# A change to a kernel

A Trainium2 kernel in Tile. Each change is traced through the code before it is run; then its result is given, and at the end why.

## The inputs

From the reference program:

~~~python
D_MODEL = 1024
BATCH = 1
SEQ = 512
DEPTH = 2
N_MIXERS = 2
SB_HEADS = 16
SB_HEAD_DIM = D_MODEL // SB_HEADS
SB_BLOCK = 128
RET_HEADS = 4
RET_QK_DIM = D_MODEL // RET_HEADS
RET_V_DIM = 2 * D_MODEL // RET_HEADS
RET_CHUNK = 128
ROPE_BASE = 10000.0
MLP_HIDDEN = 4 * D_MODEL
RMS_EPS = 1e-6
GN_EPS = 1e-6
N_SB_LAYERS = (DEPTH + N_MIXERS - 1) // N_MIXERS
N_RET_LAYERS = DEPTH // N_MIXERS
F32 = jnp.float32
DEPTH_2 = 1
CHUNK = 64
EPS = 1e-6
ATT_HEADS = 8
ATT_KV_HEADS = 2
ATT_HEAD_DIM = 64
IDX_HEADS = 8
IDX_HEAD_DIM = 64
TOPK_MAX = 256
Q_BLOCK = 128
MLSTM_HEADS = 4
MLSTM_QK_DIM = 64
MLSTM_V_DIM = 128
CONV_WIDTH = 4
MIX_A = ATT_HEADS * ATT_HEAD_DIM
MIX_B = MLSTM_HEADS * MLSTM_V_DIM
D_FF = 2816
D_IN = sum(SPLIT_WIDTHS)
_drawn_inputs = setup_inputs
def setup_inputs(seed=0):
    out = dict(first_inputs(seed))
    for name, value in second_inputs(seed + 1).items():
        if name != "x":
            out[name + "_2"] = value
    return out
def setup_inputs(seed=0):
    import zlib
    import numpy as np
    out = dict(_drawn_inputs(seed))
    spreads = {}
    factors = {'ffn1_norm_2': 5.055,
     'mix_norm_2': 3.714,
     'q_norm_2': 27.159,
     'k_norm_2': 27.619,
     'idx_k_norm_2': 26.335,
     'conv_b_2': 5.229,
     'b_i_2': 200.0,
     'b_f_2': 39.256,
     'm_head_norm_2': 47.407,
     'ffn2_norm_2': 21.759}
    for name, (base, spread) in spreads.items():
        noise = np.random.default_rng([zlib.crc32(name.encode()), seed]).standard_normal(out[name].shape)
        drawn = base * np.exp(spread * noise) if base else spread * noise
        out[name] = __import__('jax').numpy.asarray(drawn.astype(out[name].dtype))
    for name, factor in factors.items():
        out[name] = (out[name] * factor).astype(out[name].dtype)
    return out
~~~

## The kernel

This version passes the check below. Parts that the changes do not touch are left out, as marked.

~~~python
import math
import numpy as np
import concourse.bass as bass
from concourse import mybir
F32 = mybir.dt.float32
F32R = mybir.dt.float32r
I32 = mybir.dt.int32
BF16 = mybir.dt.bfloat16
AF = mybir.ActivationFunctionType
ALU = mybir.AluOpType
AX = mybir.AxisListType
S = 512
D = 1024
KT = 8
EPS = 1e-6
TOPK = min(256, S // 4)
# ... lines 17 to 25 stand in the diff
N2 = 10
ZB = 1
V1 = 4
OL = 1
FR = 0.5
PVD = 3
HL = 6
# ... lines 33 to 38 left out
ZT = 1
S1 = 16
S2 = 18
GAS = 1
C0 = 2
G1 = 2
FIRST = [(0, 512), (512, 1024), (1024, 2048)]
# ... lines 46 to 52 stand in the diff
    "C": [(3, 256, 0, 256), (2, 256, 256, 512)],
    "B": [(1, 128, 0, 384)],
    "A": [(0, 0, 0, 512)],
}
WIDTH = {"A": 512, "B": 384, "C": 512}
FRONT = {"A": 0, "B": 0, "C": 128}
class Pair:
    def __init__(self, hi, lo):
        self.hi, self.lo = hi, lo
# ... lines 62 to 64 left out
class Builder:
    def __init__(self, tc, d, out, pools):
# ... lines 67 to 77 left out
        self.whi = {}
        self.wraw = set()
        self.ready = {}
        self.uid = 0
        self.stop_at = None
    def h(self, dt=F32, p=128, n=512):
        return self.hp.tile([p, n], dt, name="h", tag="h")
# ... lines 85 to 88 left out
    def ps(self, tag, p=128, n=512):
        return self.pp.tile([p, n], F32, name="ps_" + tag, tag=tag, bufs={"m": 3, "z": 4, "o": 1}[tag])
    def const(self, name, shape, dt=F32):
        return self.cp.tile(shape, dt, name=name, tag=name)
    def mm3(self, ps, lhs, rhs, first, last, skip=False):
        mm = self.nc.tensor.matmul
        mm(ps, lhs.hi, rhs.lo, start=first, stop=False, skip_group_check=skip)
        mm(ps, lhs.lo, rhs.hi, start=False, stop=False, skip_group_check=skip)
        mm(ps, lhs.hi, rhs.hi, start=False, stop=last, skip_group_check=skip)
    def mm2(self, ps, stack, rhs, first, last):
        mm = self.nc.tensor.matmul
        mm(ps, stack, rhs.lo, start=first, stop=False)
        mm(ps, stack, rhs.hi, start=False, stop=last)
    def stack(self, f, scale=None):
        nc = self.nc
        out = []
        for b in range(2):
            t = self.h(F32R)
            a = slice(64 * b, 64 * b + 64)
            o = slice(64 - 64 * b, 128 - 64 * b)
            if scale is None:
                nc.scalar.activation(t[a], f[a], AF.Copy)
                nc.vector.tensor_tensor(t[o], f[a], t[a].bitcast(F32), ALU.subtract)
            else:
                nc.scalar.activation(t[a], f[a], AF.Copy, scale=scale[a])
# ... lines 114 to 116 left out
    def doubled(self, f):
        nc = self.nc
        out = []
        for b in range(2):
            t, lo = self.h(F32R), self.h(F32R)
            a = slice(64 * b, 64 * b + 64)
            o = slice(64 - 64 * b, 128 - 64 * b)
            nc.gpsimd.memset(lo[o].bitcast(F32), 0.0)
            nc.scalar.activation(t[a], f[a], AF.Copy)
# ... lines 126 to 129 left out
    def split(self, x):
        p = self.hpair(n=x.shape[-1])
        self.nc.scalar.activation(p.hi, x, AF.Copy)
# ... lines 133 to 147 left out
    def load_ahead(self, upto):
        while self.raw_at < min(upto, len(self.seq)):
            name, i = self.seq[self.raw_at]
            src = self.d[name]
            t = self.wp.tile([128, src.shape[2]], F32, name="raw", tag="raw", bufs=RAWS)
# ... lines 153 to 168 left out
    def prep(self, ahead=AHEAD):
# ... lines 170 to 173 left out
        wait = sum(1 if v[3] is None else 2 for v in self.subs[self.pos:self.prep_at])
        if wait >= (WAHEAD if w is None and ahead > 1 else 2 * ahead):
            return False
        self.load_ahead(k + RAWS)
        if w is None:
# ... lines 179 to 184 left out
            self.ready[self.prep_at] = Pair(hi, lo)
# ... lines 186 to 188 left out
        hi = self.wp.tile([128, w], F32R, name="whi", tag="whi", bufs=HALVES)
        lo = self.wp.tile([128, w], F32R, name="wlo", tag="wlo", bufs=HALVES)
        for a, b in FIRST[:-1] if self.prep_at == 0 else [(0, w)]:
            nc.scalar.activation(hi[:, a:b], r[:, a:b], AF.Copy)
            nc.vector.tensor_tensor(lo[:, a:b], r[:, a:b], hi[:, a:b].bitcast(F32), ALU.subtract)
        self.ready[self.prep_at] = Pair(hi, lo)
        self.prep_at += 1
        return True
    def w_src(self, n):
        name, k, x, _ = self.subs[n]
        key = WOPS[x][0]
        if key[0] == "S":
# ... lines 201 to 203 left out
    def w_sum(self, n):
        if n >= len(self.subs) or self.subs[n][3] is not None:
            return
        _, k, x, _ = self.subs[n]
# ... lines 208 to 213 left out
    def w_hi(self, n):
        if n >= len(self.subs) or self.subs[n][3] is not None or n in self.whi:
# ... lines 216 to 218 left out
        t = self.wp.tile([128, 1024], F32R, name=tag, tag=tag, bufs=HALVES)
        self.nc.scalar.activation(t[:, 0:512], src, AF.Copy)
        self.whi[n] = (t[:, 0:512], t[:, 512:1024], src)
    def next(self, name):
        assert self.subs[self.pos][0] == name, (self.subs[self.pos], name)
        while self.prep_at <= self.pos:
            self.prep(1)
# ... lines 226 to 234 stand in the diff
            yield
        self.last = ps
    def w_banks(self, any512):
        out = [self.ps("z") for _ in range(4)]
        for b in out[2:]:
            self.nc.tensor.matmul(b, self.onesr, any512, start=True, stop=True)
        return out
    def w_operands(self, X, T, lift):
        ve, sc = self.nc.vector, self.nc.scalar
        lo, hi = slice(0, 256), slice(256, 512)
        for i in range(4):
            y1, y2 = lift(2 * i), lift(2 * i + 1)
            yield
            q1, q2 = self.h(), self.h()
            ve.tensor_tensor(q1[:, lo], y1[:, lo], y1[:, hi], ALU.subtract)
            ve.scalar_tensor_tensor(q2[:, lo], q1[:, lo], -1.0, y2[:, hi], ALU.mult, ALU.subtract)
            ve.scalar_tensor_tensor(q1[:, hi], q2[:, lo], -1.0, y2[:, lo], ALU.mult, ALU.subtract)
            ve.tensor_tensor(q2[:, hi], y2[:, hi], y1[:, hi], ALU.subtract)
            yield
            p1, p2 = self.hpair(), self.hpair()
            sc.activation(p1.hi, q1, AF.Copy)
            sc.activation(p2.hi, q2, AF.Copy)
            yield
            ve.tensor_tensor(p1.lo, q1, p1.hi.bitcast(F32), ALU.subtract)
            ve.tensor_tensor(p2.lo, q2, p2.hi.bitcast(F32), ALU.subtract)
            a, b = X[2 * i], X[2 * i + 1]
            T.append({"b11": a[:, lo], "b21": b[:, lo], "b22": b[:, hi], "t1": p1[:, lo], "t4": p1[:, hi],
                      "t2": p2[:, lo], "t3": p2[:, hi]})
            yield
    def w_unit(self, name, T, banks, done):
        nc = self.nc
        n = slice(0, 256)
        a, p, b, c = [t[:, n] for t in banks]
        s = self.h()
        s5, s3 = s[:, n], s[:, 256:512]
        def before(x):
            if x == 1:
                nc.scalar.activation(b, a, AF.Copy)
            elif x == 2:
                nc.scalar.activation(s5, p, AF.Copy)
            elif x == 3:
                nc.scalar.activation(c, b, AF.Copy)
            elif x == 4:
                done[0](a)
            elif x == 5:
                nc.scalar.activation(s3, c, AF.Copy)
            elif x == 6:
                done[1](b, s5)
                done[2](p, s3)
        for x, (dst, (_, y)) in enumerate(zip((a, p, b, a, c, b, c), WOPS)):
            w = self.next(name)
            before(x)
            for k in range(4):
                self.mm3(dst, w[:, k * 128:(k + 1) * 128], T[k][y], x < 2 and k == 0, k == 3, skip=True)
                if k == 1:
                    self.prep()
# ... lines 291 to 298 stand in the diff
                for k in range(2):
                    x = X[2 * s + k][:, tt * 128:(tt + 1) * 128]
                    self.mm3(pss[tt], x, w[:, k * 512:(k + 1) * 512], s == 0 and k == 0, s == 3 and k == 1)
                    yield
                if s == 3:
                    done(tt, pss[tt])
    def g_tokens_turn(self, name, X, done):
        w = [self.next(name) for _ in range(4)]
        for tts in ((0, 1), (2, 3)):
            pss = {tt: self.ps("m") for tt in tts}
            for s in range(4):
                for tt in tts:
                    for k in range(2 * s, 2 * s + 2):
                        self.mm3(pss[tt], X[k][:, tt * 128:(tt + 1) * 128], w[s][:, k % 2 * 512:k % 2 * 512 + 512], k == 0, k == 7)
                        yield
            for tt in tts:
                done(tt, pss[tt])
    def later(self, f, *a, lag=None):
        due = self.n + (LAG if lag is None else lag)
        i = len(self.pend)
        while i and self.pend[i - 1][0] > due:
            i -= 1
        self.pend.insert(i, (due, f, a))
    def atom(self):
        self.n += 1
        while self.pend and self.pend[0][0] <= self.n:
            _, f, a = self.pend.pop(0)
# ... lines 326 to 328 left out
    def flush(self):
        while self.pend:
            _, f, a = self.pend.pop(0)
            f(*a)
    def weave(self, main, chains=()):
        n = 0
        for _ in main:
            n += 1
            self.atom()
            for c in chains:
                if n % c[1] == 0:
                    next(c[0], None)
    def rsqrt_col(self, v):
# ... lines 342 to 347 left out
        for _ in range(3):
# ... lines 349 to 352 left out
    def spread(self, ps, cols, p=128):
        for tt in range(4):
            self.nc.tensor.matmul(ps[:p, tt * 128:(tt + 1) * 128], cols(tt), self.ident, start=tt == 0, stop=tt == 3)
    def rows_of(self, ps, src, rhs, n=1, at=0, step=None, first=True, last=True):
        step = step or n
        for tt in range(4):
            c = at + tt * step
            self.nc.tensor.matmul(ps[:, c:c + n], src[:, tt * 128:(tt + 1) * 128], rhs,
                                  start=first and tt == 0, stop=last and tt == 3, skip_group_check=True)
    def sumsq(self, box, m, x, scale=1.0):
# ... lines 363 to 365 left out
        if m == 0:
            box[0], box[1:] = t, []
            return
        box.append(t)
        while len(box) > (1 if m == KT - 1 else 2):
            nc.vector.tensor_tensor(box[0], box[0], box.pop(1), ALU.add)
    def mean_sq(self, box):
        ps = self.ps("o")
        self.rows_of(ps, box[0], self.ones[:, 0:1])
        return ps[:, 0:4]
    def rstd_col(self, box):
        v = self.col()
        self.nc.vector.tensor_scalar(v, self.mean_sq(box), 1.0 / D, EPS, ALU.mult, ALU.add)
        return self.rsqrt_col(v)
    def bcast(self, rcol):
        ps = self.ps("o")
        self.spread(ps, lambda tt: rcol[:, tt:tt + 1].to_broadcast([128, 128]))
        b = self.h()
        self.nc.scalar.activation(b, ps, AF.Copy)
        return b
    def norm_soon(self, st, box, n1=N1, n2=N2):
        def one():
            st["rcol"] = self.rstd_col(box)
        def two():
            st["R"] = self.bcast(st["rcol"])
        self.later(one, lag=n1)
        self.later(two, lag=n2)
    def gain_in(self, x, g):
        nc = self.nc
        p = self.hpair()
        nc.scalar.activation(p.hi, x, AF.Copy, scale=g)
        nc.vector.scalar_tensor_tensor(p.lo, x, g, p.hi.bitcast(F32), ALU.mult, ALU.subtract)
        return p
    def lifted(self, x, g):
        y = self.h()
        self.nc.scalar.activation(y, x, AF.Copy, scale=g)
        return y
# ... lines 403 to 431 left out
    def g(self, name, k, p0=0, p1=128):
        c = GAINS[name] + k
        return self.gains[p0:p1, c:c + 1]
    def mlp(self, layer, hh, X, box, nxt):
        nc = self.nc
        st = {}
        self.norm_soon(st, box)
        U = {}
# ... lines 440 to 444 left out
        def pair_done(m):
            lo, hi = slice(0, 256), slice(256, 512)
            y, z = self.h(), self.h()
            def d11(c11):
                nc.scalar.activation(y[:, lo], c11, AF.Relu)
            def d12(p, q):
                nc.vector.tensor_tensor(y[:, hi], p, q, ALU.add)
                nc.vector.scalar_tensor_tensor(y, y, 0.0, y, ALU.max, ALU.mult)
            def d22(p, q):
                nc.vector.tensor_tensor(z[:, hi], p, q, ALU.add)
            def d21(c21):
                nc.scalar.activation(z[:, lo], c21, AF.Relu, scale=-1.0)
                nc.scalar.activation(z[:, hi], z[:, hi], AF.Relu, scale=-1.0)
                nc.scalar.activation(z, z, AF.Square)
                U[m] = self.split(y)
                U[m + 1] = self.split(z)
            return d11, d12, d22, d21
        def down_done(grp, m, ps):
            if "R2" not in st:
                st["R2"] = self.h()
                nc.vector.tensor_tensor(st["R2"], st["R"], st["R"], ALU.mult)
            t = self.h()
            nc.vector.tensor_tensor(t, ps, st["R2"], ALU.mult)
            nc.vector.tensor_tensor(hh[m], hh[m], t, ALU.add)
            if grp == 3:
                nxt(m)
        T = []
        ops = self.w_operands(X, T, lambda k: self.lifted(hh[k], self.g(f"mlp{layer}", k)))
        banks = self.w_banks(X[0].hi)
        def main():
            for grp in range(4):
                for m in range(0, 8, 2):
                    if grp == 0 and m < 2 * GC:
                        for x in range(2):
                            yield from self.g_unit(f"up{layer}", X[::2] + X[1::2])
                            self.later(up_done, m + x, self.last)
                        if m == 2 * GC - 2:
                            for _ in ops:
                                pass
                    else:
                        yield from self.w_unit(f"up{layer}", T, banks, pair_done(m))
                self.flush()
                W = [U[m] for m in range(8)]
# ... lines 488 to 492 left out
    def sb(self, nxt):
        nc = self.nc
        nc.scalar.preload_act_table_set("natural_log_exp_and_others")
        X = []
        box = [None]
# ... lines 498 to 506 left out
        hh = [None] * KT
        st = {}
# ... lines 509 to 512 left out
        def v_done(hf):
            def done(tt, ps):
                vs = [self.h(F32R) for _ in range(2)]
                def ev():
                    self.stack_values(vs, ps, st["rcol"][:, tt:tt + 1])
                self.later(ev)
                V[tt, hf] = vs
            return done
        def qk(i):
            for w in range(2):
                yield from self.g_unit("sbqk", X)
                ps = self.last
                box = {}
                def ev(ps=ps, w=w, box=box):
                    f = self.h()
                    nc.vector.scalar_tensor_tensor(f, ps, 0.125 if w == 0 else 1.0, st["R"], ALU.mult, ALU.mult)
                    Q[i, w] = self.doubled(f) if w == 0 else self.stack(f)
                self.later(ev)
        def oproj2(q):
            def ev(m, ps):
                nc.vector.tensor_tensor(hh[m], hh[m], ps, ALU.add)
                if q == 1:
                    nxt(m, hh[m])
            for m in range(8):
                if m % 4 == 0:
                    w = self.next("sbp")
                yield from self.g_unit("sbp", [O[4 + 2 * q + k] for k in range(2)], w[:, (m % 4) * 256:(m % 4) * 256 + 256])
                self.later(ev, m, self.last, lag=OL)
        def oproj(half):
            for m2 in range(4):
                w = self.next("sbo")
                for x in range(2):
                    m = 2 * m2 + x
                    yield from self.g_unit("sbo", [O[4 * half + k] for k in range(4)], w[:, x * 512:(x + 1) * 512])
                    ps = self.last
                    def ev(m=m, ps=ps):
                        nc.vector.tensor_tensor(hh[m], hh[m], ps, ALU.add)
                    self.later(ev, lag=OL)
        self.weave(self.g_tokens("sbv", X, v_done(0)))
        self.weave(qk(0))
        self.flush()
        def filler():
            for i in range(1, 8):
                yield from qk(i)
                if i == V1:
                    yield from self.g_tokens_turn("sbv", X, v_done(1))
            for m in range(KT):
                hh[m] = self.h()
                nc.sync.dma_start(out=hh[m], in_=self.d["xT"][m])
            while not all(isinstance(O.get(k), Pair) for k in range(4)):
                yield "wait"
            yield from oproj(0)
            while not all(isinstance(O.get(k), Pair) for k in (4, 5)):
                yield "wait"
            yield from oproj2(0)
# ... lines 568 to 571 left out
        def pump(n):
            for _ in range(n):
# ... lines 574 to 582 left out
        for i in range(NT + 2 + DEPTH + PVD):
            if i < NT:
                h, ch = order[i]
                while (h // 2, 1) not in Q:
# ... lines 587 to 609 left out
        self.weave(oproj2(1))
        self.flush()
        return hh
# ... lines 613 to 620 left out
    def sb_l1(self, Z, L, hc, i):
        nc = self.nc
        c = slice(FRONT[hc[1]], WIDTH[hc[1]])
# ... lines 624 to 628 left out
    def sb_l2(self, Z, L, hc, i):
        nc = self.nc
        c = slice(FRONT[hc[1]], WIDTH[hc[1]])
# ... lines 632 to 642 left out
    def sb_tri(self, Z, L, A, hc, i):
# ... lines 644 to 660 left out
        c = slice(FRONT[ch], w)
        nc.scalar.activation(e[:, c], z[:, c], AF.Exp)
        nc.scalar.activation(p.hi[:, c], e[:, c], AF.Copy)
        A[hc] = (e, p)
    def sb_alo(self, A, hc):
        e, p = A[hc]
        c = slice(FRONT[hc[1]], WIDTH[hc[1]])
        self.nc.vector.tensor_tensor(p.lo[:, c], e[:, c], p.hi[:, c].bitcast(F32), ALU.subtract)
        A[hc] = p
    def sb_pv(self, V, A, O, head):
        nc = self.nc
        ps = self.ps("m" if ZB else "o")
# ... lines 673 to 680 left out
        def ev():
            t = self.h()
            nc.scalar.activation(t[0:64], ps[64:128], AF.Copy)
# ... lines 684 to 686 left out
        self.later(ev)
    def stack_values(self, vs, ps, scale):
        nc = self.nc
        for x in range(2):
            src = ps[:, x * 256:(x + 1) * 256].rearrange("p (h c) -> p h c", c=64)
            v = vs[x].rearrange("p (h c) -> p h c", c=128)
            nc.scalar.activation(v[:, :, 0:64], src, AF.Copy, scale=scale)
            nc.vector.scalar_tensor_tensor(v[:, :, 64:128], src, scale, v[:, :, 0:64].bitcast(F32), ALU.mult, ALU.subtract)
    def mm_values(self, ps, v, a, first, last):
        mm = self.nc.tensor.matmul
        mm(ps, v, a.lo, start=first, stop=False)
        mm(ps, v, a.hi, start=False, stop=last)
    def keep(self, e, ch):
        for j, t0, c0, c1 in CHUNKS[ch]:
# ... lines 701 to 708 stand in the diff
        nc.sync.dma_start(out=cs, in_=self.d["rot"][0])
        nc.sync.dma_start(out=sn, in_=self.d["rot"][1])
        def tables():
            nc.vector.tensor_tensor(cs, cs, st["R"], ALU.mult)
# ... lines 713 to 726 stand in the diff
                    f, s, m = self.h(), self.col(1), self.col(1)
                    nc.scalar.activation(f, ps, AF.Copy, scale=st["rcol"][:, tt:tt + 1], accum_out=s)
                    nc.vector.tensor_scalar(m, s, -1.0 / 512, None, ALU.mult)
                    p = V[h, tt] = self.hpair()
                    nc.scalar.activation(p.hi, f, AF.Identity, bias=m)
# ... lines 732 to 741 stand in the diff
                nxt(m)
        def scores(h):
            q, k = Q[h, 0], Q[h, 1]
            dec = self.h()
# ... lines 746 to 752 stand in the diff
                                 c0 == 0 and x == 0, c1 == w and x == 1)
                yield
                e = self.h()
                for j, t0, c0, c1 in CHUNKS[ch]:
                    skip = j * 128 - t0
                    if skip:
                        nc.gpsimd.memset(e[:, c0:c0 + skip], 0.0)
                    nc.vector.tensor_tensor(e[:, c0 + skip:c1], z[:, c0 + skip:c1], dec[:, 0:c1 - c0 - skip], ALU.mult)
                SC[ch] = self.split(e[:, :w])
                yield
# ... lines 763 to 769 stand in the diff
                    yield
                t = self.h()
                nc.scalar.activation(t, ps, AF.Square)
                sq.append(t)
                nc.vector.tensor_tensor(G[h, et], ps, G[h, et], ALU.mult)
            for x in range(1, 4):
# ... lines 776 to 784 left out
            rs = self.ps("o")
            self.spread(rs, lambda tt: r[:, tt:tt + 1].to_broadcast([128, 128]))
            for et in range(4):
                nc.vector.tensor_tensor(G[h, et], G[h, et], rs, ALU.mult)
                Y[h, et] = self.split(G[h, et])
            yield
# ... lines 791 to 819 stand in the diff
            self.weave(proj(h), [c])
            self.flush()
            drain(c)
# ... lines 823 to 828 stand in the diff
        self.weave(out(1))
        self.flush()
    def ffn(self, which, hh, X, st, nxt, lift, after=lambda: None):
        nc = self.nc
        U = {}
        def up_done(i, pg, pu):
            z = self.h()
            nc.vector.tensor_tensor(z, pg, st["R"], ALU.mult)
            nc.scalar.activation(z, z, AF.Silu)
            nc.vector.tensor_tensor(z, pu, z, ALU.mult)
            U[i] = self.split(z)
        def pair_done(i):
            lo, hi = slice(0, 256), slice(256, 512)
            R = st["R"]
            z, u = self.h(), self.h()
            def d11(c11):
                nc.vector.tensor_tensor(z[:, lo], c11, R[:, lo], ALU.mult)
            def d12(p, q):
                nc.vector.tensor_tensor(z[:, hi], p, q, ALU.add)
                nc.vector.tensor_tensor(z[:, hi], z[:, hi], R[:, hi], ALU.mult)
                nc.scalar.activation(z, z, AF.Silu)
            def d22(p, q):
                nc.vector.tensor_tensor(u[:, hi], p, q, ALU.add)
            def d21(c21):
                nc.vector.scalar_tensor_tensor(u[:, lo], c21, -1.0, z[:, lo], ALU.mult, ALU.mult)
                nc.vector.scalar_tensor_tensor(u[:, hi], u[:, hi], -1.0, z[:, hi], ALU.mult, ALU.mult)
                U[i] = self.split(u)
            return d11, d12, d22, d21
        def down_add(m, ps, c):
            t = self.h()
            nc.vector.scalar_tensor_tensor(t[:, c], ps[:, c], 0.5, st["R"][:, c], ALU.mult, ALU.mult)
            nc.vector.tensor_tensor(hh[m][:, c], hh[m][:, c], t[:, c], ALU.add)
        def down_done(last, m, ps):
            down_add(m, ps, slice(0, 512))
            if last:
                nxt(m)
        T = []
        ops = self.w_operands(X, T, lift)
        banks = self.w_banks(X[0].hi)
        def main():
            for gi, grp in enumerate((range(0, 8), range(8, 16), range(16, 22))):
                for i in grp:
                    if i < GC:
                        yield from self.g_unit(f"gu{which}", X[::2] + X[1::2])
                        pg = self.last
                        yield from self.g_unit(f"gu{which}", X[::2] + X[1::2])
                        self.later(up_done, i, pg, self.last)
                        if i == GC - 1:
                            for _ in ops:
                                pass
                            after()
                    else:
                        yield from self.w_unit(f"gu{which}", T, banks, pair_done(i))
                self.flush()
                W = [U[i] for i in grp]
                tail = gi == 2 and which == 2
                for m in range(7 if tail else 8):
                    yield from self.g_unit(f"fd{which}" if gi < 2 else f"fe{which}", W)
                    self.later(down_done, gi == 2, m, self.last)
                if tail:
                    w = self.next(f"fe{which}")
                    for a, b in ((0, 256), (256, 512)):
                        ps = self.ps("m")
                        for k in range(6):
                            self.mm3(ps[:, a:b], w[:, k * 128:(k + 1) * 128], [x[:, a:b] for x in W][k], k == 0, k == 5)
                            yield
                        down_add(7, ps, slice(a, b))
                        nc.sync.dma_start(out=self.out[7][:, a:b], in_=hh[7][:, a:b])
        self.weave(main(), [[ops, WT]])
        self.flush()
    def head_norm(self, x, gcol, done, p=128):
# ... lines 900 to 903 left out
        def columns():
# ... lines 905 to 911 left out
            self.later(scaled, w, lag=HL)
        def scaled(w):
# ... lines 914 to 917 left out
            done(y)
        self.later(columns, lag=3)
    def transpose_to(self, ps, x):
        self.nc.tensor.transpose(ps, x, self.ident[:x.shape[0], :x.shape[0]])
    def mixer(self, hh, X, box, nxt):
# ... lines 923 to 930 left out
        st = {}
        self.norm_soon(st, box)
# ... lines 933 to 935 left out
        def small_done(i, ps):
            R = st["R"]
            nc.vector.tensor_tensor(ikx[:64], ps[:64], R[:64], ALU.mult)
            nc.vector.tensor_tensor(gw[0:32], ps[64:96], R[64:96], ALU.mult)
            nc.vector.tensor_tensor(fgx[0:4], ps[96:100], R[96:100], ALU.mult)
            self.head_norm(ikx, self.g("idxk", 0, 0, 64), ik_done, p=64)
            self.later(lambda: late.__setitem__("iw", self.topk_weights(gw)), lag=4)
        def ik_done(ikn):
            for b0 in (0, 64):
                nc.scalar.activation(IK.hi[b0:b0 + 64], ikn[:64], AF.Copy)
                nc.vector.tensor_tensor(IK.lo[b0:b0 + 64], ikn[:64], IK.hi[0:64].bitcast(F32), ALU.subtract)
            late["ik"] = True
        def scaled(ps):
            f = self.h()
            nc.vector.tensor_tensor(f, ps, st["R"], ALU.mult)
            return f
        def units(name, n, done):
            for i in range(n):
                yield from self.g_unit(name, X)
                self.later(done, i, self.last)
        IQ = {}
        def first():
            yield from units("small", 1, small_done)
            yield from units("iq", 4, lambda i, ps: IQ.__setitem__(i, self.stack(scaled(ps))))
        self.weave(first())
# ... lines 961 to 974 left out
        def mqk():
            w = self.next("mqk")
            for h in range(4):
# ... lines 978 to 980 left out
                def ev(ps=ps, h=h):
                    a = slice(64 * (h % 2), 64 * (h % 2) + 64)
                    o = slice(64 - 64 * (h % 2), 128 - 64 * (h % 2))
                    hi, lo = self.h(F32R), self.h(F32R)
                    nc.gpsimd.memset(lo[a].bitcast(F32), 0.0)
                    nc.scalar.activation(hi[a], ps[a], AF.Copy, scale=0.0625)
                    nc.scalar.activation(hi[o], ps[a], AF.Copy, scale=0.0625)
# ... lines 988 to 990 left out
                    nc.scalar.activation(k[o], ps[o], AF.Copy, scale=0.5)
                    nc.vector.scalar_tensor_tensor(k[a], ps[o], 0.5, k[o].bitcast(F32), ALU.mult, ALU.subtract)
                    MK[h] = k
                self.later(ev)
        def mv_done(tt, ps):
            p = self.hpair()
            def ev():
                rc = st["rcol"][:, tt:tt + 1]
                nc.scalar.activation(p.hi, ps, AF.Copy, scale=rc)
                nc.vector.scalar_tensor_tensor(p.lo, ps, rc, p.hi.bitcast(F32), ALU.mult, ALU.subtract)
            self.later(ev)
# ... lines 1002 to 1004 left out
        self.weave(units("mx", 4, mx_done), [choose, gate])
        choose[1] = C1
        self.weave(self.g_tokens("mv", X, mv_done), [choose, gate])
# ... lines 1008 to 1012 left out
        GA, T = {}, {}
# ... lines 1014 to 1036 left out
        def v_done(f):
                pt = self.ps("o")
                for j in range(4):
                    self.transpose_to(pt[:, j * 128:(j + 1) * 128], f[:, j * 128:(j + 1) * 128])
                for g in range(2):
                    v = self.h(F32R)
                    src = pt.rearrange("p (j x c) -> p j x c", x=2, c=64)[:, :, g]
                    vv = v.rearrange("p (j c) -> p j c", c=128)
                    nc.scalar.activation(vv[:, :, 0:64], src, AF.Copy)
                    nc.vector.tensor_tensor(vv[:, :, 64:128], src, vv[:, :, 0:64].bitcast(F32), ALU.subtract)
                    AV.append(v)
# ... lines 1048 to 1085 left out
        for _ in mls[0]:
# ... lines 1087 to 1090 left out
        for _ in att[0]:
# ... lines 1092 to 1103 left out
        def seg5():
            w = [self.next("pa"), self.next("pa")]
            pss = [self.ps("m") for _ in range(3)]
# ... lines 1107 to 1134 left out
        ps = self.ps("o")
# ... lines 1136 to 1174 left out
    def attend_all(self, AQ, KD, AV, BIAS, YA, choose, st):
# ... lines 1176 to 1179 left out
        for tb in range(4):
# ... lines 1181 to 1185 left out
            for g in range(2):
                P = []
# ... lines 1188 to 1195 left out
        for _ in prev:
# ... lines 1197 to 1203 left out
        ps = self.ps("z")
# ... lines 1205 to 1217 left out
    def attend_values(self, tb, g, P, AV, YA):
        nc = self.nc
        po = self.ps("o")
        last = None
# ... lines 1222 to 1239 left out
    def gates(self, gw, fgx, out):
# ... lines 1241 to 1243 left out
        I = self.h()
# ... lines 1245 to 1275 left out
        hi, lo = self.h(F32R), self.h(F32R)
        nc.scalar.activation(hi[0:4], M[0:4], AF.Copy)
# ... lines 1278 to 1293 left out
        ps = self.ps("o")
# ... lines 1295 to 1304 left out
    def mlstm(self, MQ, MK, MV, gates, SO, YB):
        nc = self.nc
        while "en" not in gates or 3 not in MK or 3 not in MV:
# ... lines 1308 to 1314 left out
        def spread_m(h):
# ... lines 1316 to 1320 left out
            nc.scalar.activation(MB[h], pm, AF.Copy)
# ... lines 1322 to 1335 left out
        def products(h, ch):
            c = slice(FRONT[ch], WIDTH[ch])
# ... lines 1338 to 1340 left out
            nc.scalar.activation(p.hi[:, c], e[:, c], AF.Copy)
            nc.vector.tensor_tensor(p.lo[:, c], e[:, c], p.hi[:, c].bitcast(F32), ALU.subtract)
            EW[h, ch] = p
        def values(h):
# ... lines 1345 to 1349 left out
            nc.scalar.activation(num, pn, AF.Copy)
            nc.scalar.activation(sq, pn, AF.Square)
            NUM[h] = num, sq
        def sums(h):
# ... lines 1354 to 1362 left out
            nc.scalar.activation(DEN[32 * h:32 * h + 1], ps[0:1], AF.Copy)
            nc.scalar.activation(SQ[32 * h:32 * h + 1], ps[32:33], AF.Copy)
# ... lines 1365 to 1412 left out
        while 3 not in SO:
# ... lines 1414 to 1417 left out
    def build(self):
        nc = self.nc
        P = self.panels
        P("sbv", range(2))
        P("sbqk", range(V1 + 1))
        P("sbv", range(2, 4))
        P("sbqk", range(V1 + 1, 8))
        P("sbo", [0, 1])
        P("sbp", [0, 1])
        def mlp(l):
            for g in range(4):
                for i in range(g * 4, g * 4 + 4):
                    P(f"up{l}", [i], i >= GC)
                P(f"dn{l}", range(g * 4, g * 4 + 4))
        def ffn(w):
            for g in range(2):
                for i in range(g * 8, g * 8 + 8):
                    P(f"gu{w}", [i], i >= GC)
                P(f"fd{w}", range(g * 4, g * 4 + 4))
            P(f"gu{w}", range(16, 22), True)
# ... lines 1438 to 1446 stand in the diff
        ffn(1)
        P("small", [0])
        P("iq", [0, 1])
        P("mx", [0, 1])
        P("mv", [0, 1])
        P("mo", range(MO // 2))
        P("ga", range(G1 // 2))
        P("mqk", [0])
        P("mo", range(MO // 2, 2))
        P("akv", [0])
        P("aq", [0, 1])
        P("ga", range(G1 // 2, 4))
        P("gb", range(4))
        P("pb", range(2))
# ... lines 1461 to 1466 stand in the diff
        for kt in range(KT):
            if kt in (1, 2, 4):
                w, src = self.first.pop(0)
                nc.sync.dma_start(out=w, in_=src)
            nc.sync.dma_start(out=self.xraw[kt // 4][:, kt % 4 * 512:kt % 4 * 512 + 512], in_=self.d["xT"][kt])
        ps = self.ps("o")
        for _ in range(WARM):
# ... lines 1474 to 1483 left out
        box, box2 = [None], [None]
        def ready(gain, X, hh=None):
            def f(m, h):
                self.sumsq(box, m, h)
                X.append(self.gain_in(h, self.g(gain, m)))
            return f if hh is None else lambda m: f(m, hh[m])
        stop = self.stop_at
        X = []
        hh = self.sb(ready("mlp0", X))
        if stop == "sb":
            return hh
        X, Y = [], X
        self.mlp(0, hh, Y, box, ready("mix1", X, hh))
# ... lines 1497 to 1503 stand in the diff
        def both(m):
            self.sumsq(box, m, hh[m])
            self.sumsq(box2, m, hh[m], scale=self.g("fin", m))
            X.append(self.gain_in(hh[m], self.gg[:, m:m + 1]))
        self.mlp(1, hh, Y, box, both)
        st = {}
        def two_norms():
            r1 = st["r1"] = self.rstd_col(box)
# ... lines 1512 to 1517 left out
        def spread_r():
            st["R"] = self.bcast(st["rr"])
        def residual():
            R1 = self.bcast(st["r1"])
            def one(kt):
                nc.vector.scalar_tensor_tensor(hh[kt], hh[kt], self.g("fin", kt), R1, ALU.mult, ALU.mult)
            for kt in range(KT):
                self.later(one, kt, lag=6 * kt + 6)
        self.later(two_norms, lag=N1)
        self.later(spread_r, lag=N2)
        X, Y = [], X
        self.ffn(1, hh, Y, st, ready("mixn", X, hh), lambda k: self.lifted(hh[k], self.gg[:, k:k + 1]), residual)
        if stop == "ffn1":
            return hh
        X, Y = [], X
        self.mixer(hh, Y, box, ready("f2", X, hh))
        if stop in ("mix", "dbg"):
            return hh
        st = {}
        self.norm_soon(st, box)
        self.ffn(2, hh, X, st, lambda m: nc.sync.dma_start(out=self.out[m], in_=hh[m]),
                 lambda k: self.lifted(hh[k], self.g("f2", k)))
# ... lines 1540 to 1542 left out
for _name, _w in (("mix0", 8), ("mix1", 8), ("mlp0", 8), ("mlp1", 8), ("fin", 8), ("f1", 8), ("mixn", 8), ("f2", 8),
# ... lines 1544 to 1547 left out
def _units(w, kt=8):
    K, N = w.shape
    return w.reshape(K // (128 * kt), kt, 128, N // 128, 128).transpose(0, 3, 2, 1, 4).reshape(-1, N // 128, 128, kt * 128)
def _pair(u):
    n, p, c = u.shape
    return u.reshape(n // 2, 2, p, c).transpose(0, 2, 1, 3).reshape(n // 2, p, 2 * c)
def _tok(w):
    N = w.shape[1]
    return w.reshape(2, 4, 128, N // 512, 512).transpose(3, 0, 2, 1, 4).reshape(-1, 128, 2048)
def layout(x, w_sb_in, w_sb_out, w_ret_in, w_ret_out, g_mix, g_mlp, w_mlp_up, w_mlp_down, g_final,
# ... lines 1558 to 1562 left out
    d["xT"] = x[0].T.reshape(8, 128, S)
    def full(w, kt=8):
        u = _units(w, kt)
        return _pair(u.reshape(-1, 128, kt * 128))
    def woven(a, b):
        ua, ub = _units(a)[0], _units(b)[0]
        return _pair(np.stack([ua, ub], axis=1).reshape(-1, 128, 1024))
    def quarter(w):
        return _pair(_pair(_units(w, 4).reshape(-1, 128, 512)))
    def apart(w):
        return w.reshape(8, 128, -1)[[0, 2, 4, 6, 1, 3, 5, 7]].reshape(1024, -1)
    w = w_sb_in[0]
    d["sbqk"] = woven(w[:, :1024], w[:, 1024:2048])
    d["sbv"] = _tok(w[:, 2048:])
    d["sbo"] = quarter(w_sb_out[0][:512])
    d["sbp"] = np.concatenate([_pair(_pair(_pair(_units(w_sb_out[0][r:r + 256], 2)[0]))) for r in (512, 768)])
    for l in range(2):
        d[f"up{l}"] = full(apart(w_mlp_up[l]))
# ... lines 1581 to 1589 stand in the diff
        d[f"gu{i}"] = woven(apart(wg), apart(wu))
        d[f"fd{i}"] = full(wd[:2048])
        d[f"fe{i}"] = full(wd[2048:], 6)
    w = w_in_2[0]
    small = np.zeros((1024, 128), f)
    small[:, 0:64] = w[:, 1280:1344]
    small[:, 64:68] = w[:, 2376:2380]
# ... lines 1597 to 1599 left out
    d["iq"] = full(w[:, 768:1280])
    d["akv"] = full(w[:, 512:768])
    d["aq"] = full(w[:, 0:512])
    d["mx"] = full(w[:, 1352:1864])
    d["mv"] = _tok(w[:, 1864:2376])
    d["mo"] = full(w[:, 2384:2896])
    d["ga"] = full(w[:, 2896:3920])
    d["gb"] = full(w[:, 3920:4944])
    mqk = [np.concatenate([m[h] for m in ((w_mq_2[0], w_mk_2[0]) if h % 2 == 0 else (w_mk_2[0], w_mq_2[0]))], axis=1) for h in range(4)]
    d["mqk"] = np.concatenate(mqk, axis=1).reshape(1, 128, 512)
    d["pa"], d["pb"] = quarter(w_proj_a_2[0]), quarter(w_proj_b_2[0])
    d["wo"] = full(w_out_2[0])
# ... lines 1612 to 1615 left out
    for name, vec in (("mix0", g_mix[0]), ("mix1", g_mix[1]), ("mlp0", g_mlp[0]), ("mlp1", g_mlp[1]), ("fin", g_final),
                      ("f1", ffn1_norm_2[0]), ("mixn", mix_norm_2[0]), ("f2", ffn2_norm_2[0]),
                      ("convb", conv_b_2[0]), ("mhead", m_head_norm_2[0])):
        put(name, vec.reshape(-1, 128).T)
    for name, vec in (("qn", q_norm_2[0]), ("kn", k_norm_2[0]), ("idxk", idx_k_norm_2[0])):
        put(name, np.concatenate([vec, vec]).reshape(128, 1))
    put("convw", conv_w_2[0].reshape(4, 4, 128).transpose(2, 1, 0).reshape(128, 16))
    put("bi", b_i_2[0].reshape(4, 1))
    put("bf", b_f_2[0].reshape(4, 1))
# ... lines 1625 to 1628 left out
    ang = (inv[:, None] * np.arange(S, dtype=f)[None, :]).astype(f).astype(np.float64)
    d["rot"] = np.stack([np.cos(ang), np.sin(ang)]).astype(f)
    rel = np.arange(S)[None, :] - np.arange(128)[:, None]
# ... lines 1632 to 1634 left out
def trace(tc, d, out, stop=None, manual=False):
    import contextlib
    with contextlib.ExitStack() as st:
        pool = lambda name, **kw: st.enter_context(tc.tile_pool(name=name, **kw))
        pools = (pool("const", bufs=1), pool("weights", bufs=2), pool("heap", bufs=HEAP), pool("small", bufs=24),
# ... lines 1640 to 1644 left out
        hh = b.build()
        if hh:
            for m in range(KT):
                tc.nc.sync.dma_start(out=out[m], in_=hh[m])
def kernel(**inputs):
    import concourse.bacc as bacc
    import concourse.tile as tile
    from concourse.bass_utils import run_bass_kernel_spmd
    arrays = layout(**{k: np.asarray(v) for k, v in inputs.items()})
    nc = bacc.Bacc("TRN2", target_bir_lowering=False, num_devices=1)
    d = {k: nc.dram_tensor(k, a.shape, mybir.dt.from_np(a.dtype), kind="ExternalInput").ap() for k, a in arrays.items()}
    out = nc.dram_tensor("outT", (8, 128, S), F32, kind="ExternalOutput").ap()
# ... lines 1657 to 1660 left out
    return np.ascontiguousarray(np.asarray(got).reshape(D, S).T)[None]
~~~

## The check

Each version is built for the chip and then run in the instruction-level simulator with its race detector on. The run must end, and the outputs must be finite and agree with the reference within bounds. A version can fail by a data race, a semaphore race, a deadlock, NaN or inf, wrong values, a read of memory that it has not written, or a refusal by the build. The simulator fills memory that was never written with NaN and refuses most reads of bytes that still belong to an earlier tile. Tile gives a tile its slot at its first write; tiles of one tag take their slots in the order in which the code first writes them, while other ready work may be reordered; a deadlock over slots is found when the kernel is built.

## Change 1, to the kernel above

~~~diff
--- before.py
+++ after.py
@@ -17,9 +17,9 @@
 NEG = -3.0e38
 DROP = -3.3e38
 FAR = -1.0e30
-HEAP = 70
-HALVES = 4
-RAWS = 3
+HEAP = 77
+HALVES = 3
+RAWS = 2
 DEPTH = 2
 LAG = 4
 N1 = 6
@@ -46,7 +46,7 @@
 MO = 2
 WARM = 6
 AHEAD = 2
-WAHEAD = 5
+WAHEAD = 3
 WT = 2
 GC = 2
 CHUNKS = {
@@ -226,9 +226,9 @@
         p = self.ready.pop(self.pos)
         self.pos += 1
         return p
-    def g_unit(self, name, X, w=None):
+    def g_unit(self, name, X, w=None, ps=None):
         w = w or self.next(name)
-        ps = self.ps("m")
+        ps = self.ps("m") if ps is None else ps
         n = len(X)
         for k in range(n):
             self.mm3(ps, w[:, k * 128:(k + 1) * 128], X[k], k == 0, k == n - 1)
@@ -291,8 +291,8 @@
                 if k % 2:
                     yield
         self.later(done[3], c, lag=1)
-    def g_tokens(self, name, X, done):
-        pss = [self.ps("z" if i == ZT else "m") for i in range(4)]
+    def g_tokens(self, name, X, done, pss=None):
+        pss = pss or [self.ps("z" if i == ZT else "m") for i in range(4)]
         for s in range(4):
             w = self.next(name)
             for tt in range(4):
@@ -701,8 +701,12 @@
             d = c0 + j * 128 - t0
             self.nc.gpsimd.affine_select(out=e[:, d:d + 128], in_=e[:, d:d + 128], pattern=[[1, 128]], compare_op=ALU.is_ge,
                                          fill=0.0, base=0, channel_multiplier=-1)
-    def ret(self, hh, X, box, nxt):
-        nc = self.nc
+    def ret(self, hh, X, box, nxt, lift):
+        nc = self.nc
+        T = []
+        ops = self.w_operands(X, T, lift)
+        banks = self.w_banks(X[0].hi)
+        XA = X[::2] + X[1::2]
         st = {}
         self.norm_soon(st, box)
         cs, sn = self.h(), self.h()
@@ -713,14 +717,41 @@
             nc.vector.tensor_tensor(sn, sn, st["R"], ALU.mult)
         self.later(tables, lag=N2)
         Q, V, G, SC, Y = {}, {}, {}, {}, {}
-        def rotate(h, which, p1, p2):
+        def rotate(h, which, p1, p2, sign=1.0):
             f = 1.0 if which == 0 else 1.0 / 16
             ts = [self.h() for _ in range(4)]
-            for t, p, c in zip(ts, (p1, p2, p1, p2), (cs, sn, sn, cs)):
-                nc.vector.scalar_tensor_tensor(t, p, f, c, ALU.mult, ALU.mult)
+            for t, p, c, g in zip(ts, (p1, p2, p1, p2), (cs, sn, sn, cs), (f, f * sign, f, f * sign)):
+                nc.vector.scalar_tensor_tensor(t, p, g, c, ALU.mult, ALU.mult)
             nc.vector.tensor_tensor(ts[0], ts[0], ts[1], ALU.subtract)
             nc.vector.tensor_tensor(ts[2], ts[2], ts[3], ALU.add)
             Q[h, which] = [self.split(ts[0]), self.split(ts[2])]
+        def qk_pair(h, which):
+            lo, hi = slice(0, 256), slice(256, 512)
+            p1, p2 = self.h(), self.h()
+            def d21(c21):
+                nc.scalar.activation(p2[:, lo], c21, AF.Copy)
+                rotate(h, which, p1, p2, -1.0)
+            return (lambda c11: nc.scalar.activation(p1[:, lo], c11, AF.Copy),
+                    lambda p, q: nc.vector.tensor_tensor(p1[:, hi], p, q, ALU.add),
+                    lambda p, q: nc.vector.tensor_tensor(p2[:, hi], p, q, ALU.add), d21)
+        def g_pair(h, c):
+            lo, hi = slice(0, 256), slice(256, 512)
+            R = st["R"]
+            y, z = G[h, c], G[h, c + 1] = self.h(), self.h()
+            def second(t, p, q, g):
+                nc.vector.tensor_tensor(t[:, hi], p, q, ALU.add)
+                nc.vector.scalar_tensor_tensor(t[:, hi], t[:, hi], g, R[:, hi], ALU.mult, ALU.mult)
+            def d11(c11):
+                nc.vector.tensor_tensor(y[:, lo], c11, R[:, lo], ALU.mult)
+            def d12(p, q):
+                second(y, p, q, 1.0)
+                nc.scalar.activation(y, y, AF.Silu)
+            def d21(c21):
+                nc.vector.scalar_tensor_tensor(z[:, lo], c21, -1.0, R[:, lo], ALU.mult, ALU.mult)
+                nc.scalar.activation(z, z, AF.Silu)
+                DONE.add((h, c))
+            return d11, d12, lambda p, q: second(z, p, q, -1.0), d21
+        DONE = set()
         def v_done(h):
             def done(tt, ps):
                 def ev():
@@ -732,10 +763,6 @@
                     nc.vector.scalar_tensor_tensor(p.lo, f, m, p.hi.bitcast(F32), ALU.add, ALU.subtract)
                 self.later(ev)
             return done
-        def g_done(h, c, ps):
-            f = G[h, c] = self.h()
-            nc.vector.tensor_tensor(f, ps, st["R"], ALU.mult)
-            nc.scalar.activation(f, f, AF.Silu)
         def out_done(last, m, ps):
             nc.vector.tensor_tensor(hh[m], hh[m], ps, ALU.add)
             if last:
@@ -746,7 +773,7 @@
             nc.sync.dma_start(out=dec, in_=self.d["decay"][h])
             for ch in "ABC":
                 w = WIDTH[ch]
-                z = self.ps("z")
+                z = self.ps("m")
                 for j, t0, c0, c1 in CHUNKS[ch]:
                     for x in range(2):
                         self.mm3(z[:, c0:c1], k[x][:, j * 128:(j + 1) * 128], q[x][:, t0:t0 + c1 - c0],
@@ -763,7 +790,7 @@
         def values(h):
             sq = []
             for et in range(4):
-                ps = self.ps("z")
+                ps = self.ps("m")
                 for ch in "ABC":
                     for j, t0, c0, c1 in CHUNKS[ch]:
                         self.mm3(ps[:, t0:512], V[h, j][:, et * 128:(et + 1) * 128], SC[ch][:, c0:c1], ch == "A", j == 2)
@@ -791,29 +818,36 @@
         def out(pair):
             W = [Y[2 * pair + x, et] for x in range(2) for et in range(4)]
             for m in range(8):
-                yield from self.g_unit("reto", W)
+                yield from self.g_unit("reto", W, ps=banks[m % 4])
                 self.later(out_done, pair == 1, m, self.last)
         def proj(h):
             for which in range(2):
-                yield from self.g_unit("retqk", X)
-                p1 = self.last
-                yield from self.g_unit("retqk", X)
-                self.later(rotate, h, which, p1, self.last)
-            yield from self.g_tokens("retv", X, v_done(h))
+                if h == 0:
+                    yield from self.g_unit("retqk", XA)
+                    p1 = self.last
+                    yield from self.g_unit("retqk", XA)
+                    self.later(rotate, h, which, p1, self.last)
+                else:
+                    yield from self.w_unit("retqk", T, banks, qk_pair(h, which))
+            yield from self.g_tokens("retv", X, v_done(h), banks)
         def gate(h):
-            for c in range(4):
-                yield from self.g_unit("retg", X)
-                self.later(g_done, h, c, self.last)
+            for c in (0, 2):
+                yield from self.w_unit("retg", T, banks, g_pair(h, c))
         def chain(h):
             yield from scores(h)
-            while (h, 3) not in G:
+            while (h, 2) not in DONE:
                 yield
             yield from values(h)
         def drain(c):
             for _ in c[0]:
                 pass
-        self.weave(proj(0))
+        self.weave(proj(0), [[ops, WT]])
+        for _ in ops:
+            pass
         self.flush()
+        for m in range(8):
+            nc.sync.dma_start(out=self.spill[m], in_=hh[m])
+        hh[:] = [None] * 8
         c = [chain(0), 4]
         self.weave(gate(0), [c])
         for h in range(1, 4):
@@ -823,6 +857,9 @@
             c = [chain(h), 4]
             self.weave(gate(h), [c])
             if h == 2:
+                for m in range(8):
+                    hh[m] = self.h()
+                    nc.sync.dma_start(out=hh[m], in_=self.spill[m])
                 self.weave(out(0), [c])
         self.flush()
         drain(c)
@@ -1438,9 +1475,9 @@
             P(f"fe{w}", range(4))
         mlp(0)
         for h in range(4):
-            P("retqk", [2 * h, 2 * h + 1])
+            P("retqk", [2 * h, 2 * h + 1], h > 0)
             P("retv", [2 * h, 2 * h + 1])
-            P("retg", [2 * h, 2 * h + 1])
+            P("retg", [2 * h, 2 * h + 1], True)
             if h >= 2:
                 P("reto", range((h - 2) * 4, (h - 2) * 4 + 4))
         mlp(1)
@@ -1461,6 +1498,7 @@
         P("pa", range(2))
         P("wo", range(4))
         ffn(2)
+        self.spill = nc.dram_tensor("spill", (8, 128, S), F32, kind="Internal").ap()
         self.setup()
         self.xraw = [self.wp.tile([128, 2048], F32, name="raw", tag="raw", bufs=RAWS) for _ in range(2)]
         self.load_ahead(1)
@@ -1497,7 +1535,7 @@
         if stop == "mlp0":
             return hh
         X, Y = [], X
-        self.ret(hh, Y, box, ready("mlp1", X, hh))
+        self.ret(hh, Y, box, ready("mlp1", X, hh), lambda k: self.lifted(hh[k], self.g("mix1", k)))
         if stop == "ret":
             return hh
         X, Y = [], X
@@ -1581,9 +1619,9 @@
         d[f"dn{l}"] = full(w_mlp_down[l])
     w = w_ret_in[0]
     qk = np.concatenate([w[:, :1024].reshape(1024, 4, 256), w[:, 1024:2048].reshape(1024, 4, 256)], axis=2)
-    d["retqk"] = full(qk.reshape(1024, 2048))
+    d["retqk"] = full(apart(qk.reshape(1024, 2048)))
     d["retv"] = _tok(w[:, 2048:4096])
-    d["retg"] = full(w[:, 4096:])
+    d["retg"] = full(apart(w[:, 4096:]))
     d["reto"] = full(w_ret_out[0])
     for i, (wg, wu, wd) in ((1, (ffn1_w_gate_2[0], ffn1_w_up_2[0], ffn1_w_down_2[0])),
                             (2, (ffn2_w_gate_2[0], ffn2_w_up_2[0], ffn2_w_down_2[0]))):
~~~

### Trace

**Step 1. The hunks, in order.**
- Constants: `HEAP` 70→77, `HALVES` 4→3, `RAWS` 3→2. These are the slot counts of tag `h`, tags `whi`/`wlo`, and tag `raw`.
- `WAHEAD` 5→3: how far Strassen weight operands are prepared ahead.
- `g_unit` gains `ps`, `g_tokens` gains `pss`: the PSUM bank may be passed in.
- `ret` gains `lift`, `T`, `ops`, four `z` banks and the reordered list `XA`.
- `rotate` gains `sign`; `qk_pair`, `g_pair` and `DONE` are new; `g_done` goes.
- `scores` and `values` move from tag `z` to tag `m`.
- `out`, `proj`, `gate` use the banks, and `chain` waits on `DONE`; `hh` is spilled to DRAM and reloaded at h == 2.
- Panels `retqk` (h > 0) and `retg` become Strassen panels; `spill` is declared; the `ret` call passes a lift; `retqk` and `retg` rows go through `apart`.

**Step 2. Space.** Seven more `h` tiles of 512 fp32 cost 7 × 2048 = 14336 bytes per partition. One `raw` slot less gives back 2048 × 4 = 8192 bytes. One slot less in each of `whi` and `wlo` at 1024 fp32 gives back 2 × 4096 = 8192. The sum is 16384 returned against 14336 taken, so the total shrinks.

**Step 3. RAWS = 2 at the start.** `self.xraw` holds two `raw` tiles, and `load_ahead(1)` makes a third. Can three tiles live in two slots? First writes in code order are `xraw[0]` at kt = 0, the weight tile at kt = 1 (if `self.first` holds its pieces; that line is left out), and `xraw[1]` at kt = 4. The third waits for `xraw[0]` or the weight tile. `hh` is later reloaded by `nc.sync.dma_start(out=hh[m], in_=self.d["xT"][m])`, so x need not stay in `raw`. The direct readers are in lines left out; nothing printed makes the readers of kt 0..3 depend on kt 4..7. This costs time and shows no cycle.

**Step 4. HALVES = 3 against every holder of weight halves.** A plain sub takes one `whi` and one `wlo`: `hi = self.wp.tile([128, w], F32R, name="whi", tag="whi", bufs=HALVES)`. How many subs are held at once by their users?
- `g_unit` and `w_unit` hold one, `g_tokens` one, `oproj` and `oproj2` one.
- `seg5` takes `w = [self.next("pa"), self.next("pa")]`, two.
- `g_tokens_turn` takes `w = [self.next(name) for _ in range(4)]`, four.

The last one needs a close look. It is reached in `sb`: the filler runs `for i in range(1, 8)` and at `if i == V1:` with `V1 = 4` does `yield from self.g_tokens_turn("sbv", X, v_done(1))`. Its panels are `P("sbv", range(2, 4))`, with the third argument absent as for other plain panels.

The sub width: each `w[s]` is indexed `k % 2 * 512` for two values of k, so 1024 columns, and two panels of 2048 columns give the four subs. All four come from the plain path, each with its own `whi` and `wlo` tile.

**Step 5. Slots by hand in `g_tokens_turn`.** In `whi`, w[0], w[1], w[2] can fill the three slots, once older weights have gone. w[3] is the fourth first write, and it needs a release among them.

Readers of w[0]: first trip `tts = (0, 1)`, s = 0, tt = 0 and 1; second trip `tts = (2, 3)`, s = 0, tt = 2 and 3. A tile is released only after all its accessors. So w[0] is released after the matmul of w[0] into pss[3]. The same holds for w[1] and w[2].

Readers of w[3]: first trip s = 3, which ends the groups of pss[0] and pss[1] (`k == 7`).

**Step 6. Can the second trip run ahead of w[3]?** Other ready work may be reordered, so might the scheduler run tt = 2 and 3 with w[0] early? The banks come from `self.ps("m")`, and tag `m` has 3 slots. First writes go in code order: pss[0], pss[1], pss[2], pss[3], with any `sb_pv` tile of tag `m` among them only adding pressure. pss[0] and pss[1] take two slots, pss[2] at best the third. pss[3] needs a fourth, so a tile of the tag must be released first.

- pss[0] and pss[1] are released after `stack_values` has read them, which follows their last matmul, with w[3].
- pss[2] is released after its own last matmul, also with w[3].
- An `sb_pv` tile first written in between would hold a slot itself, so it cannot supply an extra one beyond the three.

The chain is then: the write of w[3] waits for the release of w[0], w[1] or w[2]; each of these waits for its matmul into pss[3]; the first write of pss[3] waits for pss[0], pss[1] or pss[2]; each of these waits for a matmul with w[3]. That is a cycle. It holds whatever the reordering, because every edge is a data or slot dependency and not a queue order. With four slots, as before, w[3] has its own and no edge starts.

**Step 7. Does something unseen free it?** `next` returns `self.ready.pop(self.pos)`, the Pair placed by `prep`, and forces `prep` with `self.prep(1)` while `prep_at <= pos`. Nothing copies the halves elsewhere. `WAHEAD` 3 only limits preparation ahead and does not cut the four held. The omitted head of `prep` picks the operands, but the plain allocations are printed. The cycle stands.

**Step 8. The remaining places, briefly.**
- Bank seeding: `b` and `c` need their written-bits set for the copied seeds. `w_banks` sets them, and later `g_tokens` and `out` start groups over all 512 columns, which sets them again, since PSUM in the Trainium skill says a starting matmul clears the bank's bits and sets those of its columns.
- `done[3]` with lag 1 before `g_tokens`: the first yield after tt = 0, k = 0 reads `c`, before tt = 3 writes bank 3.
- `out(0)` into `proj(3)` without a flush: m = 7 is due after four atoms; `c` is written before x = 3, after six.
- Signs: `p2` is stored negated and `sign` -1.0 multiplies just the two `p2` terms; `z` in `g_pair` is negated twice over, correct.
- `DONE` gets (h, 2) in `d21` after G[h, 3] has its Silu, and every drain follows a flush.
- Spill and reload go through a DRAM tensor on the same queue. The DMA page of the Trainium skill says a queue alone does not order such a pair. Whether the framework tracks this tensor is not settled by the printed lines; it lies after the deadlock.

**Step 9. Weighing.** The new arithmetic in `ret` traces clean. The cut of `HALVES` to 3 meets a user in the first layer that holds four weight pairs at once, and with three `m` banks the second trip cannot finish early. The cycle is certain on every schedule and would be found when the kernel is built. A deadlock is the forecast.

Verdict before the run: it deadlocks (chance of passing: 4 in 100).

### Result

The version deadlocked.

~~~text
DeadlockException: Deadlock detected!
Tile raw_1297 (needed by I-1298, InstDMACopy from kernel.py::156) is waiting for a slot of tag 'raw' (without tag= or offset=, a tile's tag is its name) of pool 'weights' (bufs=2); all of that tag's slots are held by raw_1080, raw_1242.
Tile whi_1248 (needed by I-1250, InstActivation from kernel.py::192) is waiting for a slot of tag 'whi' (without tag= or offset=, a tile's tag is its name) of pool 'weights' (bufs=3); all of that tag's slots are held by whi_1082, whi_1179, whi_1244.
Tile ps_m_1452 (needed by I-1482, InstMatmult from kernel.py::95) is waiting for a slot of tag 'm' of pool 'psum' (bufs=3); all of that tag's slots are held by ps_m_1252, ps_m_1253, ps_m_1451.
Tile ps_o_1638 (needed by I-1639, InstMatmult from kernel.py::100) is waiting for a slot of tag 'o' of pool 'psum' (bufs=1); all of that tag's slots are held by ps_o_1404.
Tile ps_z_1706 (needed by I-1707, InstMatmult from kernel.py::100) is waiting for a slot of tag 'z' of pool 'psum' (bufs=4); all of that tag's slots are held by ps_z_1443, ps_z_1506, ps_z_1551, ps_z_1590.
If the tiles on a line above must be live at the same time, raise bufs= for their tag or give some of them another tag.
  line 1695, in kernel: with tile.TileContext(nc) as tc:
~~~

## Trying a fix

Step 6 found the cycle: whi_1248 is w[3], while whi_1082, whi_1179 and whi_1244 hold all 3 slots; ps_m_1452 is pss[3], behind ps_m_1252, ps_m_1253 and ps_m_1451. Taking the two panels once per trip needs one pair at a time and no extra memory.

~~~diff
--- before.py
+++ after.py
@@ -304,11 +304,11 @@
                     done(tt, pss[tt])
     def g_tokens_turn(self, name, X, done):
-        w = [self.next(name) for _ in range(4)]
         for tts in ((0, 1), (2, 3)):
             pss = {tt: self.ps("m") for tt in tts}
             for s in range(4):
+                w = self.next(name)
                 for tt in tts:
                     for k in range(2 * s, 2 * s + 2):
-                        self.mm3(pss[tt], X[k][:, tt * 128:(tt + 1) * 128], w[s][:, k % 2 * 512:k % 2 * 512 + 512], k == 0, k == 7)
+                        self.mm3(pss[tt], X[k][:, tt * 128:(tt + 1) * 128], w[:, k % 2 * 512:k % 2 * 512 + 512], k == 0, k == 7)
                         yield
             for tt in tts:
@@ -1458,4 +1458,5 @@
         P("sbv", range(2))
         P("sbqk", range(V1 + 1))
+        P("sbv", range(2, 4))
         P("sbv", range(2, 4))
         P("sbqk", range(V1 + 1, 8))
~~~

Each trip takes four subs in turn, eight in all, matching two passes over panels 2 and 3, so no pair waits for the second trip. Space stays as in change 1. The left-out body of panels likely accepts repeats. Later risks are the 77 heap tiles in ret, two raw slots under Strassen sums, and the spill's ordering; none has been reached by the failed build. Chance of passing: 64 in 100.

The patched version passed the check.

The pass confirms that the cycle is gone and that the left-out body of `panels`, at which the forecast guessed, accepts repeated panels; the patched version was not run on a chip. The patch cures the fault. It gives up the reuse of the split weights: panels 2 and 3 of `sbv` are loaded and split twice. A fourth slot in `HALVES` is another place. It costs at least 8192 bytes per partition, and by the count of step 2 change 1 leaves only 2048 of what it gave back.

## Why change 1 failed

The rule comes from the description of the check and the message: a tile takes its slot at its first write and, when all of that tag's slots are held, waits until an earlier tile of the tag is released. Before the change `HALVES = 4` equalled the number of pairs that `g_tokens_turn` held, so the last pair waited for none of the other three. The `raw`, `o` and `z` lines likely queue behind the same stall.

On a chip. The build stops while the instructions are being ordered, so no program exists and nothing reaches a chip.

The trace in hindsight. Steps 4 to 6 decided it and hold.

The patched version keeps `HEAP = 77`, `HALVES = 3`, `RAWS = 2` and `WAHEAD = 3`, the four `z` banks in `ret`, the sign handling and the spill, so the doubts of steps 3 and 8 did not fail this check. That includes the spill and reload through DRAM, which step 8 left unsettled; the pass shows only that the simulator accepted it. Step 3 rested partly on left-out lines (`self.first` and the readers of `xraw`), and step 7 on the left-out head of `prep`.

To carry over. When a change lowers the slot count of a shared tag, find the user that holds the most tiles of it at once, here `g_tokens_turn` with four. Then check whether any of them can be released before the last is written, counting the PSUM banks that an early release would need.
